# A change to a kernel

A Trainium2 kernel in raw Bass. Each change is traced through the code before it is run; then its result is given, and at the end why.

## The inputs

From the reference program:

~~~python
D_MODEL = 1024
BATCH = 1
SEQ = 256
DEPTH = 1
HEAD_DIM = 64
POOL_WIDTH = D_MODEL // 4
POOL_WINDOWS = (2, 4, 8, 16)
POOL_GROUPS = len(POOL_WINDOWS)
POOL_GROUP_DIM = POOL_WIDTH // POOL_GROUPS
ATTN_WIDTH = D_MODEL - POOL_WIDTH
ATTN_HEADS = ATTN_WIDTH // HEAD_DIM
DILATION_CFG = ((128, 1), (512, 4), (2048, 16))
N_DIL = len(DILATION_CFG)
HEADS_PER_DIL = ATTN_HEADS // N_DIL
ATTN_OUT_WIDTH = HEADS_PER_DIL * HEAD_DIM
IN_PROJ_WIDTH = POOL_WIDTH + 3 * ATTN_WIDTH
OUT_PROJ_WIDTH = POOL_WIDTH + ATTN_OUT_WIDTH
ROT_DIM = HEAD_DIM // 4
ROPE_THETA = 500000.0
D_FF = 11 * D_MODEL // 4
CONV_WIDTH = 3
BLOCK = 128
NORM_EPS = 1e-6
N_MOD = 6
DEPTH_2 = 2
ROPE_THETA_2 = 10000.0
Q_BLOCK = 128
A_HEADS = 8
A_HEAD_DIM = 64
IDX_HEADS = 8
IDX_DIM = 64
DSA_TOPK_MAX = 256
B_HEADS = 8
B_HEAD_DIM = 64
MOBA_BLOCK = 256
MOBA_TOPK = 3
MOBA_Q_CHUNK = 16
EVEN_IN_COLS = int(sum(EVEN_COLS))
EVEN_SPLITS = tuple(int(c) for c in np.cumsum(EVEN_COLS)[:-1])
C_HEADS = 16
def setup_inputs(seed=0):
    out = dict(first_inputs(seed))
    for name, value in second_inputs(seed + 1).items():
        if name != "x":
            out[name + "_2"] = value
    return out
def setup_inputs(seed=0):
    import zlib
    import numpy as np
    out = dict(_drawn_inputs(seed))
    spreads = {}
    factors = {'b_pool': 3.189,
     'conv_b': 4.742,
     'attn_norm_2': 3.709,
     'ffn_norm_2': 8.0,
     'final_norm_2': 2.838,
     'mla_q_norm_2': 8.0,
     'mla_kv_norm_2': 8.0,
     'peer_w_q_2': 3.669,
     'peer_sub_keys_2': 3.68,
     'peer_u_2': 4.106,
     'peer_v_2': 3.675}
    for name, (base, spread) in spreads.items():
        noise = np.random.default_rng([zlib.crc32(name.encode()), seed]).standard_normal(out[name].shape)
        drawn = base * np.exp(spread * noise) if base else spread * noise
        out[name] = __import__('jax').numpy.asarray(drawn.astype(out[name].dtype))
    for name, factor in factors.items():
        out[name] = (out[name] * factor).astype(out[name].dtype)
    return out
~~~

## The kernel

This version passes the check below. Parts that the changes do not touch are left out, as marked.

~~~python
import numpy as np
import concourse.bass as bass
from concourse import mybir
from contextlib import ExitStack
F32 = mybir.dt.float32
U32 = mybir.dt.uint32
I32 = mybir.dt.int32
ALU = mybir.AluOpType
ACT = mybir.ActivationFunctionType
AX = mybir.AxisListType
D = 1024
NEG = -1.0e30
# ... lines 13 to 15 left out
NG = 16
# ... lines 17 to 21 left out
PROJ = {
    "win": (D, [(512 * i, 512) for i in range(5)]),
    "hyi": (D, [(0, 512), (512, 128), (640, 512), (1152, 72), (1224, 512), (1736, 512), (2248, 512)]),
    "hyo": (D, [(0, 512), (512, 512)]),
    "mli": (D, [(0, 512), (512, 512), (1024, 32)]),
    "muq": (768, [(512 * i, 512) for i in range(3)]),
    "mkv": (256, [(512 * i, 512) for i in range(4)]),
    "mlo": (D, [(0, 512), (512, 512)]),
    "wq": (D, [(512 * i, 512) for i in range(4)]),
}
HELD = {("down", 0, 0): 0, ("down", 0, 4): 2, ("down", 0, 8): 6, ("down", 0, 12): 8, ("down", 0, 16): 10,
# ... lines 33 to 39 stand in the diff
    def put(*step):
        steps.append(step)
    def ada():
        for i in range(4, 12):
# ... lines 44 to 54 left out
            elif i in (5, 6):
                put("finish", i - 1)
            yield
    def projection(name, tiles):
        K, cols = PROJ[name[0]]
        for c in range(len(cols)):
            now = tiles[:1] if (name[0], c) == ("win", 4) else tiles
            for k0 in range(0, K // 128, 4):
                for t in now:
                    put("mm", name, tiles, c, k0, t)
                    yield 0.85 * min(4, K // 128 - k0)
            for t in now:
                put("evac", name, c, t)
    def attention(name, units, cost, beside={}):
        for u in range(units + 2):
            if u < units:
                put("score", name, u)
            for step in beside.get(u, ()):
                put(*step)
# ... lines 74 to 101 left out
    for t in range(2):
        next(win)
        put("wT", 1, t)
    put("angles")
    for n, _ in enumerate(win, 1):
# ... lines 107 to 113 left out
    for n, _ in enumerate(attention(("a1",), 8, 1.0, beside)):
# ... lines 115 to 120 left out
    for step in (("out", 0), ("sq", "y0"), ("norm", "y0"), ("add", "y0"), ("out", 1), ("sq", "f0"), ("norm", "f0"),
                 ("sq", "y1"), ("mod", "f0"), ("norm", "y1"), ("add", "y1")):
# ... lines 123 to 148 left out
    later = down_later()
    for _ in range(14):
# ... lines 151 to 156 left out
    def hybrid(t):
# ... lines 158 to 169 left out
        put("index", t)
# ... lines 171 to 198 left out
    def choose(t, l):
        def pick(g):
            for part, units in enumerate((3.0, 3.0, 2.5, 2.5, 2.5, 2.5, 0.5)):
                put("pick", t, l, g, part)
                yield units
        picking = iter(())
        for g in range(4):
            for k0 in (0, 4):
                put("mm", ("wq", t, l), (t,), g, k0, t)
                yield 3.4
                if (g, k0) == (0, 0):
                    put("sq", f"c{t}{l}")
                    put("xT", t, l, 1)
                    put("keys", t, l, 0)
                    yield 2.0
                for _, units in zip(range(4), picking):
                    yield units
            put("qturn", t, l, g)
            if g == 0:
                put("norm", f"c{t}{l}")
                for part in (1, 2, 3):
                    put("keys", t, l, part)
                yield 3.0
            picking = pick(g)
        if (t, l) == (0, 0):
            yield from picking
        else:
            left.append(picking)
# ... lines 227 to 244 stand in the diff
            steps.extend(experts[at[0]])
            at[0] += 1
    def together(until, total, *slow):
        first, spent = at[0], 0.0
        for gen in slow:
            for units in gen:
                spent += units or 1.0
                upto(min(until, first + int((until - first) * spent / total)))
        upto(until)
# ... lines 254 to 265 stand in the diff
    while ("pick", 0, 0, 0, 6) not in steps:
        next(c00)
    put("norm", "g1")
    put("add", "g1")
    together(16 + 32 * 7, PACE[0], c00, hybrid(1), choose(1, 0))
    together(16 + 32 * 8, 16.0, left.pop())
# ... lines 272 to 278 stand in the diff
    put("sq", "fin1")
    put("norm", "fin1")
    return steps
class Lane:
    def __init__(self, eng):
        self.e, self.met = eng, {}
    def wait_ge(self, sem, n):
        if self.met.get(id(sem), 0) < n:
            self.met[id(sem)] = n
            self.e.wait_ge(sem, n)
def program(nc, a, out):
    ctx = ExitStack()
    with ctx:
        def sb(name, cols, dt=F32):
            return ctx.enter_context(nc.sbuf_tensor(name, [128, cols], dt))
        def sem(name):
            return ctx.enter_context(nc.semaphore(name))
        PS = ctx.enter_context(nc.psum_tensor("PS", [128, 4096], F32))
        consts = sb("consts", C_END)
        xs = sb("xs", 2 * D)
        hs = sb("hs", 2 * D)
        hTs = sb("hTs", 8 * 256)
        gains = sb("gains", 3 * D)
# ... lines 302 to 304 left out
        gring = sb("gring", NG * D)
# ... lines 306 to 309 left out
        sel_g = sb("sel_g", 2 * 128)
        acts = sb("acts", 2 * 128)
        ipos = sb("ipos", 4, I32)
        full = [sem(f"full{i}") for i in range(NB)]
        emptied = [sem(f"emptied{i}") for i in range(NB)]
        w_landed = [sem(f"w_landed{i}") for i in range(NW + len(HELD))]
        late_down = sem("late_down")
        halves = sem("halves")
        row_landed = [sem(f"row_landed{i}") for i in range(NG)]
        l_first, l_brow, l_cols, l_x, l_gain0, l_bias1, l_gains, l_tabs, l_pool, l_gains2 = (
            sem(n) for n in ("l_first", "l_brow", "l_cols", "l_x", "l_gain0", "l_bias1", "l_gains", "l_tabs", "l_pool", "l_gains2"))
        stored = sem("stored")
        w_read = sem("w_read")
        vec, ada_read, ms_done, h_ready, x_ready, roped, top_ready, angle, gains_free, ones_ready = (
            sem(n) for n in ("vec", "ada_read", "ms_done", "h_ready", "x_ready", "roped", "top_ready", "angle",
                             "gains_free", "ones_ready"))
        gate_in, chosen, dotted, weighted, y_added, row_added = (
            sem(n) for n in ("gate_in", "chosen", "dotted", "weighted", "y_added", "row_added"))
        sq_done, rt_done, exp_done, silu_exp, sin_done, ffn_act, gate_exp, act_done, diag_ready = (
# ... lines 329 to 334 stand in the diff
        held = sem("held")
        ident = consts[:, C_ID:C_ID + 128]
        def mask(g, t):
            return consts[:, C_MASK + 256 * g + 128 * (1 - t):C_MASK + 256 * g + 256]
# ... lines 339 to 341 left out
        x = [xs[:, D * t:D * (t + 1)] for t in range(2)]
        h = [hs[:, D * t:D * (t + 1)] for t in range(2)]
        hT = hTs[:, :].rearrange("p (k s) -> p k s", k=8)
        late = [gains[:, D * i:D * (i + 1)] for i in range(3)]
# ... lines 346 to 349 left out
        hbank, vbank = PS[:, 1024:2048], PS[:, 2048:3072]
        ybank = [PS[:, 512 * i:512 * (i + 1)] for i in (6, 7)]
        slot = [wring[:, 2048 * i:2048 * (i + 1)].rearrange("p (k n) -> p k n", n=512) for i in range(NW)]
        slot += [gring[:, D * i:D * i + (1024 if key[2] == 20 else 2048)].rearrange("p (k n) -> p k n", n=512)
                 for key, i in HELD.items()]
        row = [gring[:, D * i:D * (i + 1)] for i in range(NG)]
        gain = late + [gring[:, 13 * D:14 * D]]
# ... lines 357 to 365 left out
        mod = gring[:, 0:6 * D]
        sh_m, sc_m, gt_m, sh_f, sc_f, gt_f = (mod[:, D * i:D * (i + 1)] for i in range(6))
        poolB = gring[:, 6 * D:8 * D].rearrange("p (s g t) -> p s g t", s=2, g=4)
        bp = gring[:, 8 * D:8 * D + 512]
        wp = gring[0:64, 8 * D + 512:8 * D + 768].rearrange("p (g c) -> p g c", g=4)
        accs = [gring[:, 12 * D + 512 * i:12 * D + 512 * i + 512] for i in range(2)]
# ... lines 372 to 390 left out
        kf = work[:, 4608:6144].rearrange("p (h w) -> p h w", w=96)
        mkT = keep[:, 0:4096].rearrange("p (b s) -> p b s", b=16)
        mv = keep[:, 4096:6144].rearrange("p (t c) -> p t c", t=2)
        mqT = hTs[0:96, :].rearrange("p (b s) -> p b s", b=16)
# ... lines 395 to 402 stand in the diff
        norm_n = {s[1]: n for s, n in counted(("xnorm", "norm")).items() if s[0] == "norm"}
        h_n = {s[1]: n for n, s in enumerate((s for s in steps if s[0] == "mod" or (
            s[0] == "norm" and (s[1][0] in "hcm" or s[1][:3] == "fin"))), 1)}
        x_n = {s[1]: n for s, n in counted(("add",)).items()}
# ... lines 407 to 414 stand in the diff
        first_sum, last_sum, last_add = set(), set(), {}
        for tile in ((0, 0), (0, 1), (1, 0), (1, 1)):
            sums = [key for key in sum_n if key[0:2] == tile]
            first_sum.add(sums[0])
# ... lines 419 to 424 stand in the diff
        for s in steps:
            if s[0] == "evac" and (s[1][0], s[2]) == ("win", 3) or s[0] == "mrope" or (
                    s[0] == "evac" and s[1][0] == "hyi" and s[2] < 6):
                roped_n[s] = len(roped_n) + 1
        loads = []
        for s in steps:
            if s[0] == "ada":
                loads.append((s, 1))
            elif s[0] == "mm" and s[5] == s[2][0]:
                loads.append((("mm", s[1], s[3], s[4]), 1))
            elif s[0] == "keys" and s[3] == 0:
                loads.append((s[0:3], 1))
            elif s[0] == "wout":
                loads += [(("wout", c, 0), 1) for c in range(2)]
            elif s[0] == "up" and (s[1], s[2]) != (0, 1):
                loads += [(("up", s[1], g), 2) for g in range(2)]
            elif s[0] == "down" and s[1] == 0 and s[3] % 4 == 0:
                loads.append((("down", s[2], s[3]), 1))
        w_at, w_before, tally = {}, {}, [0] * NW
        for n, key in enumerate(HELD):
            w_at[key] = (NW + n, 16)
        ringed = [load for load in loads if load[0] not in HELD]
        for n, (key, parts) in enumerate(ringed):
# ... lines 448 to 451 left out
        ada_n = {(i, g): 2 * n + g + 1 for n, i in enumerate(ADA) for g in range(2)}
        w_free = {s: (ada_read, ada_n[s[1:]]) for s, _ in loads if s[0] == "ada" and s[1] >= 4}
# ... lines 454 to 466 left out
        def unit(name, u):
            if name[0] == "a1":
                t, hh = u // 4, u % 4
                segs = []
                for g in range(3):
                    hd = 4 * g + hh
                    r = 64 * (hd % 2)
                    segs.append((qkT[r:r + 64, hd // 2, 128 * t:128 * t + 128], qkT[r:r + 64, 6 + hd // 2, :],
# ... lines 475 to 477 left out
            if name[0] == "ml":
                ob = work[:, 3072:4096]
                return t, [(mqT[:, u, :], mkT[0:96, u, :], lambda kt: mv[:, kt, 64 * u:64 * u + 64],
                            mask(3, t))], float(np.float32(96 ** -0.5)), ob[:, 64 * u:64 * u + 64]
# ... lines 482 to 502 left out
        def tensor_engine(eng):
# ... lines 504 to 517 left out
            def ready(key):
                b, n, _ = use[key]
# ... lines 520 to 536 left out
            def ada(i, g):
# ... lines 538 to 544 left out
                b, n_full, _ = use[("total", i)]
                s, landed = w_at[("ada", i, g)]
                pe.wait_ge(w_landed[s], landed)
# ... lines 548 to 551 left out
            def total(i):
                if i >= 4:
                    take(("total", i), "vec")
                b, _, _ = use[("total", i)]
# ... lines 556 to 596 left out
            def mm(name, tiles, c, k0, t):
# ... lines 598 to 605 left out
                b, n_full, _ = use[("mm", name, c, t)]
                ps = PS[:, 512 * b:512 * b + n]
                key = ("mm", name, c, k0)
                s, landed = w_at[key]
                pe.wait_ge(w_landed[s], landed)
# ... lines 611 to 644 left out
            def score(name, u):
                t, segs, _, _ = unit(name, u)
# ... lines 647 to 663 left out
            def value(name, u):
                t, segs, _, _ = unit(name, u)
# ... lines 666 to 684 left out
            def apart(key, lhs, kt, groups, banks):
                for t in range(2):
                    for c in groups:
                        b, ps = take((*key, t, c))
                        for k in range(kt):
                            load = ("wout", c, 0)
                            s, landed = w_at[load]
                            pe.wait_ge(w_landed[s], landed)
# ... lines 693 to 699 left out
            def down(t, c, k):
# ... lines 701 to 706 left out
                s, landed = w_at[load]
                pe.wait_ge(w_landed[s], landed)
                first, last = (0, 21) if t == 0 or c == 0 else (8, 7)
# ... lines 710 to 720 left out
            def up(ch, half):
                if half or ch == 0:
                    if half == 0 or ch:
                        take(("ug", ch), "vec")
                        take(("uv", ch), "vec")
                c0, n = ((0, 128) if half == 0 else (128, 128)) if ch == 0 else (0, 256)
                if ch == 0:
                    for _, i0 in h_groups(f"f{half}"):
                        ready(("hT", f"f{half}", i0))
                for key, off in ((("ug", ch), 0), (("uv", ch), 256)):
                    b, n_full, _ = use[key]
                    for j in range(2):
                        for k in range(8):
                            s, landed = w_at[("up", ch, k // 4)]
                            pe.wait_ge(w_landed[s], landed)
# ... lines 736 to 747 left out
            def index(t):
# ... lines 749 to 753 left out
                for g in range(8):
                    r = 64 * (g % 2)
                    b, ps = take(("index", t, g), "act")
# ... lines 757 to 770 left out
            def keys(t, l, part):
                s, landed = w_at[("keys", t, l)]
                pe.wait_ge(w_landed[s], landed)
# ... lines 774 to 778 left out
                if part == 3:
                    w_free[("keys", t, l)] = (full[b], use[("ky", t, l, 12)][1])
            def qturn(t, l, g):
# ... lines 782 to 785 left out
                b, ps = take(("pick", t, l, g), "vec")
                for j in range(4):
                    ins = pe.e.matmul(ps[:, 128 * j:128 * j + 128], cqT[:, 4 * g + j, :], kyT[:, 4 * g + j, :],
                                      start=True, stop=True)
                ins.then_inc(full[b], 1)
            def expert(l, t, hd, j):
# ... lines 792 to 808 stand in the diff
                    "qturn": qturn, "v": expert}
            for s in steps:
                if s[0] in does:
                    does[s[0]](*s[1:])
        def emptying(lane, me, copy):
            def arrived(key):
                b, n, _ = use[key]
# ... lines 816 to 820 left out
            def there(key):
                b, n, _ = use[key]
                lane.wait_ge(emptied[b], n)
            def turned(key, n, dst, before=None):
                for i0 in range(0, n, 4):
                    if use[(*key, i0)][2] == me:
                        if before:
                            before()
# ... lines 829 to 832 left out
            def hturn(name, *_):
# ... lines 834 to 864 left out
            def attturn(name, u):
                pt, back = unit_bufs(name, u)[2:]
                ptv = pt.rearrange("p (b q) -> p b q", q=128)
                def before():
                    if u >= back:
                        arrived(("value", name, u - back))
                turned(("pt", name, u), unit_blocks(name, u), lambda i0, n: ptv[:, i0:i0 + n, :], before)
# ... lines 872 to 905 left out
        def scalar_engine(eng):
# ... lines 907 to 910 left out
            def start():
                s = small[:, 448:480]
                there("c")
                ac.e.activation(s[:, 0:8], cT8, ACT.Exp, scale=-1.0).then_inc(silu_exp, 1)
# ... lines 915 to 921 left out
            def rows_ready(name):
# ... lines 923 to 933 left out
                elif name[0] == "f":
                    ac.wait_ge(x_ready, x_n[f"y{t}"])
                elif name[0] == "h":
                    ac.wait_ge(x_ready, x_n[f"g{t}"])
                elif name[0] == "c":
                    for c in range(2):
                        there(("mm", (("hyo", "mlo")[int(name[2])], t), c, t))
                elif name[2:]:
# ... lines 942 to 945 left out
            def norm(name):
                t, src, n, _, _, junk = norm_of(name)
                c = norm_small(name)
                rows_ready(name)
                if name == "g1":
                    ac.e.activation(h[1][:, 0:512], ybank[0], ACT.Square, accum_out=c[0])
                    ac.e.activation(h[1][:, 512:1024], ybank[1], ACT.Square, accum_out=c[1]).then_inc(sq_done, 1)
# ... lines 953 to 957 left out
                ac.e.activation(c[2], c[0], ACT.Sqrt, bias=eps, scale=1.0 / n).then_inc(rt_done, 1)
            def angles():
                for n, dst in enumerate((ss, cc), 1):
# ... lines 961 to 965 left out
            def score(name, u):
                t, segs, scale, _ = unit(name, u)
# ... lines 968 to 970 left out
                ac.e.activation(p, p, ACT.Exp, bias=s[:, 4:5], scale=scale, accum_out=s[:, 5:6]).then_inc(exp_done, 1)
# ... lines 972 to 975 left out
            def index(t):
                nk = 128 * (t + 1)
                for g in range(8):
                    q = work[:, 3584 + 256 * (g % 2):3584 + 256 * (g % 2) + nk]
                    ps = arrived(("index", t, g))
                    if g >= 2:
                        ac.wait_ge(index_read, 8 * t + g - 1)
                    freed(("index", t, g), ac.e.activation(q, ps[:, 0:nk], ACT.Relu))
            def keys(t, l, part):
# ... lines 985 to 987 left out
            def qturn(t, l, g):
# ... lines 989 to 992 left out
            def pick(t, l, g, part):
                if part == 5:
                    ga = sel_g[:, 128 * t + 32 * g:128 * t + 32 * g + 32]
                    ac.wait_ge(gate_in, chosen_n[(t, l, g)])
                    ac.wait_ge(h_ready, h_n[f"c{t}{l}"])
                    ac.e.activation(ga, ga, ACT.Exp, scale=root(t, l)).then_inc(gate_exp, 1)
            def gate(l, t, hd):
# ... lines 1000 to 1017 stand in the diff
                if j in mine:
# ... lines 1019 to 1025 stand in the diff
                if s[0] in own:
                    own[s[0]](*s[1:])
        index_read = sem("index_read")
        def vector_engine(eng):
# ... lines 1030 to 1077 left out
            def ada(i, g):
                ac = accs[i % 2]
                s, landed = w_at[("ada", i, g)]
                ve.wait_ge(w_landed[s], landed)
                if g == 0:
                    n = ADA.index(i)
# ... lines 1084 to 1086 left out
                mine = range(4) if i >= 4 else range(2)
                for k in mine:
# ... lines 1089 to 1125 left out
            def xnorm():
                c = norm_small("x")
                ve.wait_ge(sq_done, 2)
                e.tensor_scalar(c[1], c[0], 1.0 / D, EPS, ALU.mult, ALU.add).then_inc(ms_done, 1)
# ... lines 1130 to 1144 left out
            def norm(name):
                t, src, n, g, dst, _ = norm_of(name)
# ... lines 1147 to 1165 left out
            def add(name):
                t = int(name[1])
                gt = gt_m if name[0] == "y" else gt_f
                if name == "g1":
# ... lines 1170 to 1174 left out
                    e.tensor_tensor(x[1], x[1], h[1], ALU.add).then_inc(x_ready, 1)
# ... lines 1176 to 1178 left out
                e.tensor_tensor(x[t], x[t], y, ALU.add).then_inc(x_ready, 1)
# ... lines 1180 to 1217 left out
            def evac(name, c, t):
                key = ("mm", name, c, t)
                if name[0] == "win" and c == 3:
# ... lines 1221 to 1224 left out
                    last, total = rope(src, src, t, TR16, 24, work[:, o:o + 384], work[:, o + 512:o + 896])
# ... lines 1226 to 1232 left out
                elif name[0] == "hyi" and c < 6:
# ... lines 1234 to 1239 left out
                    last, total = rope(dst.rearrange("p (h w) -> p h w", w=64),
# ... lines 1241 to 1260 left out
                    ve.wait_ge(*freed(("py", t), e.tensor_tensor(cat[:, t, 0:256], ps[:, 0:256], bp[:, 0:256], ALU.add)))
                    done(e.tensor_tensor(cat[:, t, 0:256], cat[:, t, 0:256], bp[:, 256:512], ALU.mult))
            def score(name, u):
                t, segs, scale, _ = unit(name, u)
# ... lines 1265 to 1282 left out
                for g, (_, _, _, m) in enumerate(segs):
                    ps = arrived(("score", name, u, g))
                    last = freed(("score", name, u, g), e.tensor_tensor_reduce(
                        buf[:, nk * g:nk * g + nk], ps[:, 0:nk], m[:, 0:nk], 1.0, LOW, ALU.add, ALU.max, s[:, g:g + 1]))
                    ve.wait_ge(*last)
# ... lines 1288 to 1291 left out
                e.tensor_scalar(s[:, 4:5], top, -scale, None, ALU.mult).then_inc(top_ready, 1)
# ... lines 1293 to 1296 left out
            def value(name, u):
                t, _, _, dst = unit(name, u)
# ... lines 1299 to 1309 left out
            def up(ch, half):
# ... lines 1311 to 1314 left out
                for j in range(2):
                    jj = 2 * ch + j
                    acc = acc_[:, 256 * j:256 * j + 256]
                    gp = gate_ps[:, 256 * j:256 * j + 256]
                    ve.wait_ge(*done(e.tensor_scalar(acc, gp, cwT[:, 44 + jj:45 + jj], cwT[:, 66 + jj:67 + jj],
                                                     ALU.mult, ALU.add)))
                    ve.wait_ge(*done(e.scalar_tensor_tensor(acc[:, 1:256], gp[:, 0:255], cwT[:, 22 + jj:23 + jj],
# ... lines 1322 to 1330 left out
                freed(("uv", ch), e.tensor_tensor(gT[:, 2 * ch:2 * ch + 2, :],
                                                  acc_.rearrange("p (j s) -> p j s", j=2),
                                                  ps.rearrange("p (j s) -> p j s", j=2), ALU.mult))
# ... lines 1334 to 1339 left out
            def index(t):
# ... lines 1341 to 1353 left out
            def mrope_key(t):
# ... lines 1355 to 1357 left out
                last, total = rope(krt.unsqueeze(1), kr, t, TR32, 1, h[t][:, 0:32], h[t][:, 32:64])
# ... lines 1359 to 1361 left out
            def mrope(t):
# ... lines 1363 to 1367 left out
                last, total = rope(qv, qv, t, TR32, 16, h[t][:, 0:512], h[t][:, 512:1024])
# ... lines 1369 to 1376 left out
            def pick(t, l, g, part):
# ... lines 1378 to 1388 left out
                ga = sel_g[:, 128 * t + 32 * g:128 * t + 32 * g + 32].rearrange("p (h k) -> p h k", h=2)
# ... lines 1390 to 1392 left out
                if part == 0:
                    arrived(("pick", t, l, g))
                    for i, s in zip(ks, sc):
                        done(e.max(tv[:, i, 0:8], s))
                    so_far()
                    for i, s in zip(ks, sc):
                        done(e.max_index(ti[:, i, 0:8], tv[:, i, 0:8], s))
                    for i, s in zip(ks[:3], sc):
                        done(e.match_replace(tmp[:, i % 4, :], tv[:, i, 0:8], s, LOW))
                    freed(("pick", t, l, g), e.match_replace(tmp[:, ks[3] % 4, :], tv[:, ks[3], 0:8], sc[3], LOW))
                elif part == 1:
                    so_far()
                    there(("pick", t, l, g))
# ... lines 1406 to 1410 left out
                elif part == 2:
# ... lines 1412 to 1423 left out
                elif part == 3:
# ... lines 1425 to 1432 left out
                elif part in (4, 5):
# ... lines 1434 to 1445 left out
                    ve.wait_ge(*done(e.tensor_tensor(eqh, eqh, tfh[:, :, s_, :].unsqueeze(2).to_broadcast([128, 2, 16, 16]),
                                                     ALU.mult)))
                    ve.wait_ge(*done(e.tensor_reduce(ee[:, 32 * s_:32 * s_ + 32], eq, AX.X, ALU.add)))
                else:
                    so_far()
                    ve.wait_ge(*done(e.scalar_tensor_tensor(ef[:, 0:32], ee[:, 0:32], 128.0, ee[:, 32:64], ALU.mult,
                                                            ALU.add)))
                    if l:
                        ve.wait_ge(*done(e.tensor_scalar(ef[:, 0:32], ef[:, 0:32], float(16384 * l), None, ALU.add)))
                    ic = 128 * t + 32 * g
                    done(e.tensor_copy(sel_idx[:, ic:ic + 32], ef[:, 0:32]))
                    ve.wait_ge(gate_exp, chosen_n[(t, l, g)])
                    ve.wait_ge(*done(e.tensor_reduce(s8[:, 0:2], ga, AX.X, ALU.add)))
                    ve.wait_ge(*done(e.reciprocal(s8[:, 2:4], s8[:, 0:2])))
                    e.tensor_tensor(ga, ga, s8[:, 2:4].unsqueeze(2).to_broadcast([128, 2, 16]), ALU.mult).then_inc(chosen, 1)
            def hold():
                ve.wait_ge(h_ready, h_n["c11"])
                for b in range(2, 6):
                    ve.wait_ge(emptied[b], max(n for bank, n, _ in use.values() if bank == b))
# ... lines 1465 to 1475 stand in the diff
                ve.wait_ge(act_done, round_n[(l, t, hd)])
                ve.wait_ge(chosen, chosen_n[(t, l, hd // 2)])
                e.tensor_tensor(acts[:, c0:c0 + 16], acts[:, c0:c0 + 16], sel_g[:, c0:c0 + 16],
# ... lines 1479 to 1493 stand in the diff
                    ve.wait_ge(row_added, adds[-1])
                    ve.wait_ge(summed, sums[-1])
                    for n in range(2):
                        xn = x[t][:, 512 * n:512 * n + 512]
                        ins = e.tensor_tensor(xn, ybank[n], xn, ALU.add)
                    ins.then_inc(y_added, 1)
            own = {"start": start, "ada": ada, "finish": finish, "widen": widen, "shift": shift, "xnorm": xnorm, "xscale": xscale, "norm": norm, "add": add,
                   "angles": angles, "score": score, "value": value, "fold": fold, "up": up, "gfold": gfold,
                   "index": index, "mrope": mrope, "hold": hold, "u": dot, "gate": gate, "v": expert, "pick": pick}
            first = {"mod": modulate, "turn": attturn, "lin": mrope_key}
            own.update({"columns": columns, "hTe": hturn_gain, "lin": linturn, "xT": xturn})
            after = {"evac": evac, "py": py}
            for s in steps:
                for part in (first, does, own, after):
                    if s[0] in part:
                        part[s[0]](*s[1:])
        def sync_engine(eng):
            sp = Lane(eng)
            def weights(key, parts):
                s, _ = w_at[key]
# ... lines 1514 to 1518 left out
            def group(landed, *pairs):
                for dst, src in pairs:
                    sp.e.dma_start(dst, src).then_inc(landed, 16)
# ... lines 1522 to 1543 left out
            def poolload():
                group(l_pool, (gring[:, 6 * D:8 * D], a["pool_band"]),
# ... lines 1546 to 1573 left out
            def keys(t, l, part):
                if part:
                    return
                s, _ = w_at[("keys", t, l)]
                sp.wait_ge(*w_free[w_before[("keys", t, l)]])
# ... lines 1579 to 1596 left out
            does = {"start": start, "ada": ada, "angles": angles, "poolload": poolload, "mm": mm, "wout": wout, "up": up,
                    "warm": warm, "down": down, "keys": keys, "norm": norm}
            for s in steps:
                if s[0] in does:
                    does[s[0]](*s[1:])
# ... lines 1602 to 1631 stand in the diff
        block.scalar(scalar_engine)
        block.gpsimd(gpsimd_engine)
        block.sync(sync_engine)
def shape_constants():
    c = np.zeros((128, C_END), np.float32)
    c[:, C_ID:C_ID + 128] = np.eye(128, dtype=np.float32)
    t = (128 * np.arange(2)[None, :, None] + np.arange(128)[:, None, None])
    s = np.arange(256)[None, None, :]
    d = t - s
    m = np.zeros((128, 4, 2, 256), np.float32)
    for g, ok in enumerate(((d >= 0) & (d <= 128), (d >= 0) & (d % 4 == 0), (d >= 0) & (d % 16 == 0), d >= 0)):
        m[:, g] = np.where(ok, 0.0, NEG)
    c[:, C_MASK:C_MASK + 1024] = m[:, :, 1].reshape(128, 1024)
    f8 = np.float32(500000.0) ** (-np.arange(0, 16, 2, dtype=np.float32) / np.float32(16))
    f32_ = np.float32(1) / (np.float32(10000.0) ** (np.arange(0, 64, 2, dtype=np.float32) / np.float32(64)))
    f16 = np.float32(1) / (np.float32(10000.0) ** (np.arange(0, 32, 2, dtype=np.float32) / np.float32(32)))
    c[:, C_FREQ:C_FREQ + 112] = np.concatenate([f8, f8, f32_, f32_, f16, f16])
    c[:, C_SGN:C_SGN + 112] = np.concatenate([v * np.ones(n) for n in (8, 32, 16) for v in (-1, 1)])
    c[:, C_IOTA:C_IOTA + 16] = np.arange(16)
    tt, sx = np.arange(256)[None, :], np.arange(256)[:, None]
    band = np.zeros((256, 4, 256), np.float32)
    for g, w in enumerate((2, 4, 8, 16)):
        inside = (sx <= tt) & (sx > tt - w)
        band[:, g] = inside / np.minimum(tt + 1, w) - (sx == tt)
    band = band.reshape(2, 128, 4, 256).transpose(1, 0, 2, 3).reshape(128, 2048)
    return {"consts": c, "pool_band": np.ascontiguousarray(band)}
_INS = ["x", "c", "positions", "w_ada", "b_ada", "g_pre_mix", "g_post_mix", "g_pre_ffn", "g_post_ffn", "w_in",
        "w_pool", "b_pool", "pool_scale", "w_out", "w_up", "conv_w", "conv_b", "w_down", "positions_2",
        "attn_norm_2", "ffn_norm_2", "final_norm_2", "hyb_w_in_2", "hyb_w_out_2", "mla_w_in_2", "mla_q_norm_2",
        "mla_kv_norm_2", "mla_w_uq_2", "mla_w_ukv_2", "mla_w_out_2", "peer_w_q_2", "peer_sub_keys_2", "peer_u_2",
        "peer_v_2"]
def kernel(**inputs):
    import concourse.bacc as _bacc
    from concourse import mybir as _mybir
# ... lines 1666 to 1672 stand in the diff
        v = np.ascontiguousarray(value)
        arrays[f"in_{name}_dram"] = v
        args[name] = nc.dram_tensor(f"in_{name}_dram", v.shape, _mybir.dt.from_np(v.dtype),
                                    kind="ExternalInput").ap()
    out = nc.dram_tensor("out_0_dram", (1, 256, 1024), _mybir.dt.float32, kind="ExternalOutput").ap()
# ... lines 1678 to 1680 left out
~~~

## The check

Each version is built for the chip and then run in the instruction-level simulator with its race detector on. The run must end, and the outputs must be finite and agree with the reference within bounds. A version can fail by a data race, a semaphore race, a deadlock, NaN or inf, wrong values, a read of memory that it has not written, or a refusal by the build. The simulator fills memory that was never written with NaN and refuses most reads of bytes that still belong to an earlier tile.

## Change 1, to the kernel above

~~~diff
--- before.py
+++ after.py
@@ -33,7 +33,12 @@
         ("down", 0, 20): 4, ("down", 1, 0): 12, ("down", 1, 4): 14}
 SPOTS = {0: (0, 512), 512: (1536, 64), 640: (512, 512), 1152: (1664, 64), 1224: (1024, 512), 1736: (1792, 512)}
 def by_vector(l, t, hd, j):
-    return j % 2 == 1 and (hd < 4 and not ((l, t) == (0, 0) and hd < 2) or (l, t) == (1, 1))
+    if paired(l, t):
+        return j % 2 == 1 and hd > 0
+    return j % 2 == 1 and hd < 4 and not ((l, t) == (0, 0) and hd < 2)
+def paired(l, t):
+    return (l, t) == (1, 1)
+LAG = 2
 ROUNDS = [(l, tile, hd) for l in range(2) for tile in range(2) for hd in range(8)]
 def order():
     steps = []
@@ -227,18 +232,28 @@
     left = []
     experts = []
     waiting = []
-    for now, past in zip(ROUNDS + [None], [None] + ROUNDS):
-        if now == (1, 1, 1):
-            waiting = waiting + [("hold",)]
+    single = [r for r in ROUNDS if not paired(*r[:2])]
+    pairs = [(*r, j) for r in ROUNDS if paired(*r[:2]) for j in range(16)]
+    for now, past in zip(single, [None] + single):
         for j in range(16):
-            if now:
-                experts.append(waiting + [("u", *now, j)])
+            experts.append(waiting + [("u", *now, j)])
+            waiting = []
+            if past:
+                experts.append([("v", *past, j)])
+        waiting = [("gate", *now)]
+    for n in range(len(pairs) + LAG):
+        if n < 8:
+            for j in (2 * n, 2 * n + 1):
+                experts.append(waiting + [("v", *single[-1], j)])
                 waiting = []
-            if past:
-                experts.append(waiting + [("v", *past, j)])
-                waiting = []
-        if now:
-            waiting = [("gate", *now)]
+        step = []
+        if n < len(pairs):
+            if pairs[n][2:] == (1, 0):
+                step.append(("hold",))
+            step.append(("u", *pairs[n]))
+        if n >= LAG:
+            step.append(("v", *pairs[n - LAG]))
+        experts.append(step)
     at = [0]
     def upto(n):
         while at[0] < min(n, len(experts)):
@@ -254,12 +269,9 @@
     hy = hybrid(0)
     for _ in hy:
         if steps[-1][0] in ("score", "turn", "value"):
-            next(later)
+            for _ in zip(range(2), later):
+                pass
     c00 = choose(0, 0)
-    while ("qturn", 0, 0, 0) not in steps:
-        next(c00)
-    for _ in later:
-        pass
     while ("pick", 0, 0, 0, 5) not in steps:
         next(c00)
     put("sq", "g1")
@@ -272,7 +284,7 @@
     together(16 + 32 * 15, PACE[1], mla(0), choose(0, 1))
     together(16 + 32 * 16, 16.0, left.pop())
     together(16 + 32 * 23, PACE[2], mla(1), choose(1, 1))
-    together(16 + 32 * 24, 16.0, left.pop())
+    together(16 + 32 * 23 + 24, 16.0, left.pop())
     put("sq", "fin0")
     put("norm", "fin0")
     upto(10 ** 6)
@@ -329,6 +341,8 @@
             sem(n) for n in ("sq_done", "rt_done", "exp_done", "silu_exp", "sin_done", "ffn_act", "gate_exp",
                              "act_done", "diag_ready"))
         summed = sem("summed")
+        pair_act = sem("pair_act")
+        pair_weighted = sem("pair_weighted")
         last_half = sem("last_half")
         wide_ready = sem("wide_ready")
         shifted = sem("shifted")
@@ -395,8 +409,7 @@
         kyT = work[:, 0:2048].rearrange("p (b n) -> p b n", b=16)
         cqT = work[:, 2048:4096].rearrange("p (b n) -> p b n", b=16)
         qc = work[:, 6656:7168]
-        utab = a["peer_u_2"].rearrange("l n d -> (l n) d")
-        vtab = a["peer_v_2"].rearrange("l n d -> (l n) d")
+        table = a["peer_uv"].rearrange("l n d -> (l n) d")
         steps = order()
         def counted(kinds):
             return {s: n for n, s in enumerate((s for s in steps if s[0] in kinds), 1)}
@@ -407,8 +420,20 @@
         unit_n = {s[1:]: n for s, n in counted(("score",)).items()}
         chosen_n = {s[1:4]: n for s, n in counted(("pick",)).items() if s[4] == 6}
         chosen_n = {key: n // 7 for key, n in chosen_n.items()}
-        gather_n = {s: n - 1 for s, n in counted(("u", "v")).items()}
-        gathers = [s for s in steps if s[0] in "uv"]
+        place, behind, slot_users, landings, free = {}, {}, {}, [0] * NG, 0
+        for s in (s for s in steps if s[0] in "uv"):
+            if s[0] == "v" and paired(*s[1:3]):
+                continue
+            i, n = free % NG, 2 if paired(*s[1:3]) else 1
+            landings[i] += 16
+            behind[s] = [slot_users[m] for m in range(i, i + n) if m in slot_users]
+            for m in range(i, i + n):
+                slot_users[m] = s if n == 1 else ("v", *s[1:])
+            place[s] = (i, landings[i])
+            if n == 2:
+                place[("v", *s[1:])] = (i + 1, landings[i])
+            free += n
+        landed_in = {s: i - (s[0] == "v" and paired(*s[1:3])) for s, (i, _) in place.items()}
         dot_n = {s[1:]: n for s, n in counted(("u",)).items()}
         sum_n = {s[1:]: n for n, s in enumerate((s for s in steps if s[0] == "v" and not by_vector(*s[1:])), 1)}
         add_n = {s[1:]: n for n, s in enumerate((s for s in steps if s[0] == "v" and by_vector(*s[1:])), 1)}
@@ -419,6 +444,7 @@
             last_sum.add(sums[-1])
             last_add[tile] = ([sum_n[sums[-1]]], [n for key, n in add_n.items() if key[0:2] == tile])
         round_n = {r: n for n, r in enumerate(ROUNDS, 1)}
+        pair_n = {key: n for n, key in enumerate((key for key in dot_n if paired(*key[:2])), 1)}
         last_of = [("v", l, t, 7, 15) for l, t in ((0, 0), (0, 1), (1, 0), (1, 1))]
         y_n = {(s[1], s[2]): n for n, s in enumerate(last_of, 1)}
         roped_n = {}
@@ -792,17 +818,17 @@
                 if by_vector(l, t, hd, j):
                     return
                 n = sum_n[(l, t, hd, j)]
-                i = gather_n[("v", l, t, hd, j)]
+                i, landed = place[("v", l, t, hd, j)]
                 if (l, t, hd, j) in first_sum and y_n[(l, t)] > 1:
                     pe.wait_ge(y_added, y_n[(l, t)] - 1)
                 elif (l, t, hd, j) in first_sum:
                     pe.wait_ge(x_ready, x_n["g1"])
                 pe.wait_ge(diag_ready, n)
-                pe.wait_ge(row_landed[i % NG], 16 * (i // NG + 1))
+                pe.wait_ge(row_landed[landed_in[("v", l, t, hd, j)]], landed)
                 d = diags[:, 128 * (n % 4):128 * (n % 4) + 128]
                 first, last = (l, t, hd, j) in first_sum, (l, t, hd, j) in last_sum
-                pe.e.matmul(ybank[0], d, row[i % NG][:, 0:512], start=first, stop=last)
-                pe.e.matmul(ybank[1], d, row[i % NG][:, 512:1024], start=first, stop=last).then_inc(summed, 1)
+                pe.e.matmul(ybank[0], d, row[i][:, 0:512], start=first, stop=last)
+                pe.e.matmul(ybank[1], d, row[i][:, 512:1024], start=first, stop=last).then_inc(summed, 1)
             does = {"start": start, "columns": columns, "ada": ada, "total": total, "wT": wturn, "mod": hturn, "hT": hturn, "mm": mm, "pm": pm, "qk": qkturn, "py": py, "score": score,
                     "turn": attturn, "value": value, "cat": catturn, "wout": wout, "up": up, "down": down, "hqk": hqk,
                     "index": index, "obT": obT, "lin": linturn, "mqk": mqk, "xT": xturn, "keys": keys,
@@ -1000,18 +1026,36 @@
                 c0 = 128 * t + 16 * hd
                 ac.wait_ge(dotted, 16 * round_n[(l, t, hd)])
                 ac.e.activation(acts[:, c0:c0 + 16], acts[:, c0:c0 + 16], ACT.Gelu).then_inc(act_done, 1)
-                if (l, t, hd) == (1, 1, 7):
+            def pair_gate(l, t, hd, j):
+                if not paired(l, t):
+                    return
+                c = 128 * t + 16 * hd + j
+                n = pair_n[(l, t, hd, j)]
+                ac.wait_ge(dotted, dot_n[(l, t, hd, j)])
+                ac.e.activation(acts[:, c:c + 1], acts[:, c:c + 1], ACT.Gelu).then_inc(pair_act, 1)
+                ac.wait_ge(chosen, chosen_n[(t, l, hd // 2)])
+                ac.wait_ge(pair_act, n)
+                ac.e.activation(acts[:, c:c + 1], acts[:, c:c + 1], ACT.Copy,
+                                scale=sel_g[:, c:c + 1]).then_inc(pair_weighted, 1)
+                if (hd, j) == (7, 15):
                     ac.e.activation(small[:, 22:23], small[:, 20:21], ACT.Sqrt)
             def diagonal(l, t, hd, j):
                 c = 128 * t + 16 * hd + j
                 n = sum_n[(l, t, hd, j)]
                 d = diags[:, 128 * (n % 4):128 * (n % 4) + 128]
-                ac.wait_ge(weighted, round_n[(l, t, hd)])
+                if paired(l, t):
+                    ac.wait_ge(pair_weighted, pair_n[(l, t, hd, j)])
+                else:
+                    ac.wait_ge(weighted, round_n[(l, t, hd)])
                 if n > 4:
                     ac.wait_ge(summed, n - 4)
                 ac.e.activation(d, ident, ACT.Copy, scale=acts[:, c:c + 1]).then_inc(diag_ready, 1)
             def expert(l, t, hd, j):
                 mine = [i for i in range(16) if not by_vector(l, t, hd, i)]
+                if paired(l, t):
+                    if j in mine:
+                        diagonal(l, t, hd, j)
+                    return
                 if j == 0:
                     for i in mine[:2]:
                         diagonal(l, t, hd, i)
@@ -1019,7 +1063,7 @@
                     for i in mine[mine.index(j) + 2:mine.index(j) + 3]:
                         diagonal(l, t, hd, i)
             own = {"start": start, "xnorm": xnorm, "sq": norm, "angles": angles, "warm": warm, "score": score, "up": up,
-                   "index": index, "keys": keys, "qturn": qturn, "pick": pick, "gate": gate, "v": expert}
+                   "index": index, "keys": keys, "qturn": qturn, "pick": pick, "gate": gate, "u": pair_gate, "v": expert}
             for s in steps:
                 if s[0] in does:
                     does[s[0]](*s[1:])
@@ -1465,11 +1509,11 @@
                 e.tensor_copy(hbank, h[1]).then_inc(held, 1)
                 ve.wait_ge(held, 1)
             def dot(l, t, hd, j):
-                i = gather_n[("u", l, t, hd, j)]
+                i, landed = place[("u", l, t, hd, j)]
                 c = 128 * t + 16 * hd + j
                 ve.wait_ge(h_ready, h_n[f"c{t}{l}"])
-                ve.wait_ge(row_landed[i % NG], 16 * (i // NG + 1))
-                e.tensor_tensor_reduce(row[i % NG], row[i % NG], hbank if (l, t) == (1, 1) and hd else h[t], 1.0, 0.0, ALU.mult, ALU.add,
+                ve.wait_ge(row_landed[i], landed)
+                e.tensor_tensor_reduce(row[i], row[i], hbank if (l, t) == (1, 1) and hd else h[t], 1.0, 0.0, ALU.mult, ALU.add,
                                        acts[:, c:c + 1]).then_inc(dotted, 1)
             def gate(l, t, hd):
                 c0 = 128 * t + 16 * hd
@@ -1479,15 +1523,18 @@
                                 ALU.mult).then_inc(weighted, 1)
             def expert(l, t, hd, j):
                 if by_vector(l, t, hd, j):
-                    n, i = add_n[(l, t, hd, j)], gather_n[("v", l, t, hd, j)]
+                    n, (i, landed) = add_n[(l, t, hd, j)], place[("v", l, t, hd, j)]
                     c = 128 * t + 16 * hd + j
-                    ve.wait_ge(weighted, round_n[(l, t, hd)])
-                    ve.wait_ge(row_landed[i % NG], 16 * (i // NG + 1))
+                    if paired(l, t):
+                        ve.wait_ge(pair_weighted, pair_n[(l, t, hd, j)])
+                    else:
+                        ve.wait_ge(weighted, round_n[(l, t, hd)])
+                    ve.wait_ge(row_landed[landed_in[("v", l, t, hd, j)]], landed)
                     if n > 1:
                         ve.wait_ge(row_added, n - 1)
                     in_x = (l, t) != (1, 1)
-                    e.scalar_tensor_tensor(x[t] if in_x or (hd, j) == (7, 15) else vbank, row[i % NG], acts[:, c:c + 1],
-                                           x[t] if in_x or (hd, j) == (0, 1) else vbank, ALU.mult,
+                    e.scalar_tensor_tensor(x[t] if in_x or (hd, j) == (7, 15) else vbank, row[i], acts[:, c:c + 1],
+                                           x[t] if in_x or (hd, j) == (1, 1) else vbank, ALU.mult,
                                            ALU.add).then_inc(row_added, 1)
                 if (hd, j) == (7, 15):
                     sums, adds = last_add[(l, t)]
@@ -1602,30 +1649,31 @@
             sp.wait_ge(stored, 48)
         def gpsimd_engine(eng):
             gp = Lane(eng)
-            def gather(kind, table, l, t, hd, j):
-                i = gather_n[(kind, l, t, hd, j)]
+            def gather(kind, l, t, hd, j):
+                both = paired(l, t)
+                if both and kind == "v":
+                    return
+                i, _ = place[(kind, l, t, hd, j)]
                 c = 128 * t + 16 * hd + j
-                if i >= NG:
-                    before = gathers[i - NG]
+                for before in behind[(kind, l, t, hd, j)]:
                     if before[0] == "u":
                         gp.wait_ge(dotted, dot_n[before[1:]])
                     elif by_vector(*before[1:]):
                         gp.wait_ge(row_added, add_n[before[1:]])
                     else:
                         gp.wait_ge(summed, sum_n[before[1:]])
-                else:
+                if not behind[(kind, l, t, hd, j)]:
                     gp.wait_ge(late_down, 1)
-                if i == 5:
-                    gp.wait_ge(x_ready, x_n["g1"])
+                    if i == 5:
+                        gp.wait_ge(x_ready, x_n["g1"])
                 gp.wait_ge(chosen, chosen_n[(t, l, hd // 2)])
-                gp.e.indirect_dma_start(out=row[i % NG], out_offset=None, in_=table,
+                rows, width = (table, 2 * D) if both else (table[:, 0:D], D) if kind == "u" else (table[:, D:2 * D], D)
+                gp.e.indirect_dma_start(out=gring[:, D * i:D * i + width], out_offset=None, in_=rows,
                                         in_offset=bass.IndirectOffsetOnAxis(ap=sel_idx[:, c:c + 1], axis=0)
-                                        ).then_inc(row_landed[i % NG], 16)
+                                        ).then_inc(row_landed[i], 16)
             for s in steps:
-                if s[0] == "u":
-                    gather("u", utab, *s[1:])
-                elif s[0] == "v":
-                    gather("v", vtab, *s[1:])
+                if s[0] in "uv":
+                    gather(*s)
         block = ctx.enter_context(nc.Block())
         block.tensor(tensor_engine)
         block.vector(vector_engine)
@@ -1666,7 +1714,8 @@
     from concourse.bass_utils import run_bass_kernel_spmd as _run
     nc = _bacc.Bacc("TRN2", target_bir_lowering=False, num_devices=1, dynamic_dma_scratch_size=8192)
     arrays, args = {}, {}
-    given = {n: inputs[n] for n in _INS if n[:9] != "positions"}
+    given = {n: inputs[n] for n in _INS if n[:9] != "positions" and n[:6] not in ("peer_u", "peer_v")}
+    given["peer_uv"] = np.concatenate([inputs["peer_u_2"], inputs["peer_v_2"]], -1)
     given["pos"] = np.concatenate([np.asarray(inputs[n]).reshape(2, 128).T for n in ("positions", "positions_2")], 1)
     given.update(shape_constants())
     for name, value in given.items():
~~~

### Trace

1. Hunks in order.
   - `by_vector`: for tile (1,1), now odd j with hd > 0. Adds `paired` and `LAG = 2`.
   - `order()`: 24 single rounds, then 128 pair steps whose "v" follows two steps behind; `hold` moves to pair (1,0).
   - `later` is drained two at a time inside `hybrid(0)`; two loops go.
   - The last `together` ends at 16+32·23+24.
   - Two semaphores: `pair_act`, `pair_weighted`.
   - `table` replaces `utab` and `vtab`.
   - `place`, `behind`, `landings`, `landed_in` replace `gather_n`; `pair_n` is new.
   - Tensor `expert` reads `row[i]` by `place`.
   - Scalar: `pair_gate` on "u"; `diagonal` and `expert` branch on `paired`.
   - Vector: `dot` and `expert` use `place`; the first vbank add becomes (1,1).
   - Pool: gathers of width D or 2D into `gring`.
   - Host: `peer_uv` by concatenation on the last axis.

2. Schedule counts. The singles loop makes 16 + 23·32 = 752 entries. Each n from 0 to 7 then adds three entries (two single "v", one step), so 776, which is the new `together` bound. The last single is (1,0,7); pairs 0..15 are (1,1,0,0..15). At n=0 the steps are v0, v1, u-pair0. At n=2 they are v4, v5, u-pair2, v-pair0. At n=7: v14, v15, u-pair7, v-pair5. `hold` comes at n=16, entry 784, after `left.pop()` was consumed, so the later picks precede it in every engine's list.

3. Does a pair ever straddle the ring end? Singles before pair n are 24·16 + 23·16 + 2(n+1) while n<8 and 24·16 + 24·16 after that, an even number, and each pair adds two. So i is even and i+1 is at most 15. `gring[:, D * i:D * i + width]` stays inside 16·D.

4. Do the landing counts fit? A pair adds 16 to `row_landed[i]` only. Its "v" has `place` (i+1, landings[i]) and `landed_in` i+1−1 = i, so both halves wait on the semaphore that the DMA increments. A single "v" in an odd slot counts on its own semaphore. These agree.

5. Can a gather overwrite a live row? `behind` takes the users of both slots, and a pair is recorded as its "v". During n<8 four slots go per step, so pair n meets the "v" of pair n−4, issued at step n−2. From n=15 on it meets a "v" eight steps back, issued six steps before; pairs 8 to 14 meet a single "v" or the "v" of one of pairs 4 to 6, issued three or more steps before. The "v" waits on `pair_weighted`, which follows `dotted`, so the dot has finished with slot i as well. Repeated waits are dropped by `Lane.wait_ge`. No cycle appears here.

6. `if not behind[...]` holds for the first 16 gathers only, and `i == 5` inside it is the sixth one, which matches the old test.

7. `pair_gate`: waits `dotted` at this dot's number, then Gelu in place increments `pair_act`; it waits `chosen` and `pair_act`, then Copy with `scale=sel_g[:, c:c + 1]` increments `pair_weighted`. The ScalarE page allows a per-partition scale operand. The same-engine dependence is covered by `pair_act`, so the column is ordered.

8. Next the `diags` ring. PE waits `pe.wait_ge(diag_ready, n)` where n is `sum_n`, the rank of the "v" in step order. This is sound only if the scalar engine issues its diagonals in that same rank order. Is that so where singles and pairs interleave?

9. Let B be the sums before round (1,0,7). That round has hd=7, so `by_vector` is false for all j and all 16 are sums. Pair hd=0 has `hd > 0` false, so those go to PE also. From step 2 the ranks are: v0..v5 are B+1..B+6, v-pair0 is B+7, v6 is B+8, v7 is B+9, v-pair1 is B+10.

10. Scalar issue order. For a single at j=0 `mine[:2]` gives diagonals 0 and 1, and then each j issues `mine[mine.index(j) + 2:mine.index(j) + 3]`, which is j+2. So by v5 diagonals 0..7 of the single are issued, that is ranks B+1..B+6, B+8, B+9. For a pair `diagonal(l, t, hd, j)` is issued at its own "v" step with no look-ahead. So rank B+7 is the ninth diagonal issued, after B+8 and B+9.

11. Does any wait stop the two early ones? B+8 waits `summed` at B+4 and B+9 waits `summed` at B+5. Both depend on earlier sums only, so both proceed. `diag_ready` reaches B+7 when single 6's diagonal (rank B+8) finishes.

12. PE at v-pair0: `pe.wait_ge(diag_ready, n)` with n = B+7 is thus met by the seventh increment, while pair0's diagonal is the ninth. Its other wait is `row_landed`, which only says the gathered row arrived. PE has no wait on `pair_weighted`. The matmuls read `diags` slot (B+7) % 4, which still holds the diagonal of rank B+3.

13. Does something else order the write against the read? The scalar write into that slot waits `pair_weighted` and `summed` at B+3; its scalar predecessors wait at most `summed` B+5. None waits for sum B+7, and PE does not wait for the ninth increment. So ScalarE's write of `d` and TensorE's read of `d` are unordered. Engines synchronize only through semaphores, as the Trainium skill's architecture page states. The same pattern recurs for pairs 1 to 5 while singles run ahead.

14. Is this rather a semaphore race? All increments of `diag_ready` come from the scalar engine in a fixed order, so the count is met by one determinate increment; it is simply the wrong one. Nor is it a deadlock: step n+1's second single, issued during step n, waits only for step n's first single sum.

15. Remaining places. vbank: the first vector add of tile (1,1) is now (1,1,1,1), reading `x[t]` and writing vbank after `hold`; `hbank` is read only for hd ≥ 1, also after `hold`. These agree. Draining of `later` depends on lines left out; whether two per attention step exhausts it cannot be counted. The column-sliced `table[:, D:2 * D]` as an indirect source is a new operand form; the Trainium skill does not say how its row stride or offset is taken.

16. Forecast: the certain fault on printed lines is the unordered access to the `diags` slot at v-pair0, from diagonals issued out of `sum_n` order. The detector should report a data race there. Stale weights would also give wrong values, but the race is met first. A build refusal of the sliced indirect source is a lesser possibility.

Verdict before the run: it fails with a data race (chance of passing: 4 in 100).

### Result

The version was refused by the build.

~~~text
AssertionError: indirect_dma_start: the indexed AP [[2048, 32768], [1, 1024]] (in_ when in_offset is given, out when out_offset is given) must be contiguous. The chip reads each indexed row at base + index * (product of the sizes after the offset axis) and ignores the AP's strides. Index a contiguous view instead, for example flatten the tensor and multiply the indices by the real row stride.
  line 1727, in kernel: program(nc, args, out)
  line 1681, in program: block.gpsimd(gpsimd_engine)
  line 1676, in gpsimd_engine: gather(*s)
  line 1671, in gather: gp.e.indirect_dma_start(out=gring[:, D * i:D * i + width], out_offset=None, in_=rows,
~~~

## Why change 1 failed

Another version passed the same check. Against the failing version (the hunks that bear on the fault; one other is left out):

~~~diff
--- before.py
+++ after.py
@@ -242,8 +242,8 @@
                 experts.append([("v", *past, j)])
         waiting = [("gate", *now)]
     for n in range(len(pairs) + LAG):
-        if n < 8:
-            for j in (2 * n, 2 * n + 1):
+        if n < 2:
+            for j in range(8 * n, 8 * n + 8):
                 experts.append(waiting + [("v", *single[-1], j)])
                 waiting = []
         step = []
@@ -409,7 +409,7 @@
         kyT = work[:, 0:2048].rearrange("p (b n) -> p b n", b=16)
         cqT = work[:, 2048:4096].rearrange("p (b n) -> p b n", b=16)
         qc = work[:, 6656:7168]
-        table = a["peer_uv"].rearrange("l n d -> (l n) d")
+        tables = {"u": a["peer_u_2"].rearrange("l n d -> (l n) d"), "v": a["peer_v_2"].rearrange("l n d -> (l n) d")}
         steps = order()
         def counted(kinds):
             return {s: n for n, s in enumerate((s for s in steps if s[0] in kinds), 1)}
@@ -1494,7 +1494,7 @@
                     so_far()
                     ve.wait_ge(*done(e.scalar_tensor_tensor(ef[:, 0:32], ee[:, 0:32], 128.0, ee[:, 32:64], ALU.mult,
                                                             ALU.add)))
-                    if l:
+                    if l and not paired(l, t):
                         ve.wait_ge(*done(e.tensor_scalar(ef[:, 0:32], ef[:, 0:32], float(16384 * l), None, ALU.add)))
                     ic = 128 * t + 32 * g
                     done(e.tensor_copy(sel_idx[:, ic:ic + 32], ef[:, 0:32]))
@@ -1667,7 +1667,7 @@
                     if i == 5:
                         gp.wait_ge(x_ready, x_n["g1"])
                 gp.wait_ge(chosen, chosen_n[(t, l, hd // 2)])
-                rows, width = (table, 2 * D) if both else (table[:, 0:D], D) if kind == "u" else (table[:, D:2 * D], D)
+                rows, width = (a["last_uv"], 2 * D) if both else (tables[kind], D)
                 gp.e.indirect_dma_start(out=gring[:, D * i:D * i + width], out_offset=None, in_=rows,
                                         in_offset=bass.IndirectOffsetOnAxis(ap=sel_idx[:, c:c + 1], axis=0)
                                         ).then_inc(row_landed[i], 16)
@@ -1714,8 +1714,8 @@
     from concourse.bass_utils import run_bass_kernel_spmd as _run
     nc = _bacc.Bacc("TRN2", target_bir_lowering=False, num_devices=1, dynamic_dma_scratch_size=8192)
     arrays, args = {}, {}
-    given = {n: inputs[n] for n in _INS if n[:9] != "positions" and n[:6] not in ("peer_u", "peer_v")}
-    given["peer_uv"] = np.concatenate([inputs["peer_u_2"], inputs["peer_v_2"]], -1)
+    given = {n: inputs[n] for n in _INS if n[:9] != "positions"}
+    given["last_uv"] = np.concatenate([inputs["peer_u_2"][1], inputs["peer_v_2"][1]], -1)
     given["pos"] = np.concatenate([np.asarray(inputs[n]).reshape(2, 128).T for n in ("positions", "positions_2")], 1)
     given.update(shape_constants())
     for name, value in given.items():
~~~

The change packs both expert tables into one: `given["peer_uv"] = np.concatenate([inputs["peer_u_2"], inputs["peer_v_2"]], -1)`, flattened to `table`, whose rows hold 2·1024 = 2048 elements. Rounds outside tile (1,1) still need only half a row, so `gather` passes `table[:, 0:D]` or `table[:, D:2 * D]` as `in_`.

Either view has pattern [[2048, 32768], [1, 1024]]: 32768 rows, 1024 elements taken, 2048 from row to row. It is not contiguous. The first single "u" gather already uses it, and the builder stops there. The full-width pair gather on `table` would be contiguous.

The deciding rule comes from the message: each indexed row is read at base + index · (product of the sizes after the offset axis), and strides are ignored. The step would be 1024 where the rows lie 2048 apart.

The repair cures the cause. `rows, width = (a["last_uv"], 2 * D) if both else (tables[kind], D)` indexes whole tensors: separate u and v tables with 1024-element rows for singles, and layer 1's joined table with 2048-element rows for pairs. Since `last_uv` holds layer 1 alone, `if l and not paired(l, t):` drops the 16384 offset for the pair tile.

On a chip. The build refuses this version, so no program exists and nothing reaches a chip.

The trace in hindsight. Step 15 reached the deciding operand, `table[:, D:2 * D]`, called it "a new operand form", and stopped. Step 16 then ranked a refusal as "a lesser possibility". The printed code gave the shape: rows joined on the last axis to 2048, sliced to D = 1024, so row step and row length differ, whereas the old `utab` and `vtab` were whole flattened tables. That mismatch in the only indirect DMA deserved first rank, since a refusal comes before any simulated race.

Steps 8 to 11 hold on the printed lines: the first "v" of a pair has rank B+7, and eight diagonals of the last single round are issued before its own, so the count in `pe.wait_ge(diag_ready, n)` is met too early. Step 12 is wrong that `row_landed` is TensorE's only other wait there. The key (1,1,0,0) is in `first_sum`, so TensorE first executes `pe.wait_ge(y_added, y_n[(l, t)] - 1)`, here for 3.

The third increment of `y_added` comes from the vector engine at the last single "v", rank B+21, after it has waited for `summed` at that sum. TensorE issues that sum only after B+7, so this is a cycle. Step 14's denial of a deadlock is therefore false, and so are the race of step 13 and its forecast in step 16: past the refusal, TensorE would stop before it reads the `diags` slot.

Step 13 also miscounts the order. Only pairs 1 to 4 repeat it, since pair 5 has rank B+22 and its diagonal is the twenty-second issued. Step 5 says that the "v" waits on `pair_weighted`, but for a sum TensorE has only the `diag_ready` count, which for pairs 0 to 4 does not stand for the pair's own diagonal.

The build stopped before any run, so the deadlock is read from the code and was not observed. The passing version removes both the cycle and the wrong order: `for j in range(8 * n, 8 * n + 8):` with `n < 2` issues all sixteen single "v" before `n >= LAG` admits a pair's.

To carry over. When a change joins tables and gathers from a column slice of the result, compare the indexed view's row step with the product of its sizes after the offset axis; this builder refuses the indirect DMA if they differ.
